# A change to a kernel

A Trainium2 kernel in raw Bass. Each change is traced through the code before it is run; then its result is given, and at the end why.

## The inputs

From the reference program:

~~~python
D_MODEL = 2048
BATCH = 1
SEQ = 256
DEPTH = 1
D_CONV = 512
N_CONV_GROUPS = 4
D_ATT = 1024
N_HEADS = 8
HEAD_DIM = 128
D_CFM = 512
N_CFM_GROUPS = 4
D_MIX = D_CONV + D_ATT + D_CFM
D_IN = 3 * D_CONV + 3 * D_ATT + 2 * D_CFM
SHORT_CONV_W = 3
CFM_CONV_W = 31
MOBA_BLOCK = 256
MOBA_TOPK = 3
Q_CHUNK = 64
N_GROUPS = 4
EXPERTS_PER_GROUP = 8
N_EXPERTS = N_GROUPS * EXPERTS_PER_GROUP
TOPK_IN_GROUP = 2
D_EXPERT = 512
ROW_BLOCK = 128
EPS = 1e-6
NEG = -1e30
kernel_name = 'hymba_parallel_conv_moba_conformer_hmoe'
_drawn_inputs = setup_inputs
def setup_inputs(seed: int = 0) -> dict:
    key = jax.random.key(seed)
    ks = jax.random.split(key, 20)
    L, D = DEPTH, D_MODEL
    def nrm(k, shape, scale):
        return jax.random.normal(k, shape, jnp.float32) * scale
    return {
        'x': nrm(ks[0], (BATCH, SEQ, D), 1.0),
        'norm1_g': 1.0 + nrm(ks[1], (L, D), 0.01),
        'w_in': nrm(ks[2], (L, D, D_IN), D ** -0.5),
        'conv_a_w': nrm(ks[3], (L, SHORT_CONV_W, D_CONV), SHORT_CONV_W ** -0.5),
        'conv_c_w': nrm(ks[4], (L, CFM_CONV_W, D_CFM), CFM_CONV_W ** -0.5),
        'conv_c_b': nrm(ks[5], (L, D_CFM), 0.01),
        'ln_c_g': 1.0 + nrm(ks[6], (L, D_CFM), 0.01),
        'ln_c_b': nrm(ks[7], (L, D_CFM), 0.01),
        'w_out': nrm(ks[8], (L, D_MIX, D), D_MIX ** -0.5),
        'norm2_g': 1.0 + nrm(ks[9], (L, D), 0.01),
        'router_g_w': nrm(ks[10], (L, D, N_GROUPS), D ** -0.5),
        'router_g_b': nrm(ks[11], (L, N_GROUPS), 0.01),
        'router_e_w': nrm(ks[12], (L, D, N_EXPERTS), D ** -0.5),
        'router_e_b': nrm(ks[13], (L, N_EXPERTS), 0.01),
        'w_gate': nrm(ks[14], (L, N_EXPERTS, D, D_EXPERT), D ** -0.5),
        'w_up': nrm(ks[15], (L, N_EXPERTS, D, D_EXPERT), D ** -0.5),
        'w_down': nrm(ks[16], (L, N_EXPERTS, D_EXPERT, D), D_EXPERT ** -0.5),
        'final_g': 1.0 + nrm(ks[17], (D,), 0.01),
    }
def setup_inputs(seed=0):
    import zlib
    import numpy as np
    out = dict(_drawn_inputs(seed))
    spreads = {}
    factors = {'norm1_g': 2.909,
     'conv_c_b': 3.441,
     'ln_c_g': 14.004,
     'ln_c_b': 49.054,
     'norm2_g': 3.218,
     'router_g_b': 8.883,
     'router_e_b': 19.693,
     'final_g': 180.779}
    for name, (base, spread) in spreads.items():
        noise = np.random.default_rng([zlib.crc32(name.encode()), seed]).standard_normal(out[name].shape)
        drawn = base * np.exp(spread * noise) if base else spread * noise
        out[name] = __import__('jax').numpy.asarray(drawn.astype(out[name].dtype))
    for name, factor in factors.items():
        out[name] = (out[name] * factor).astype(out[name].dtype)
    return out
~~~

## The kernel

This version passes the check below. Parts that the changes do not touch are left out, as marked.

~~~python
from contextlib import ExitStack
import concourse.bass as bass
from concourse import mybir
ALU = mybir.AluOpType
ACT = mybir.ActivationFunctionType
AX = mybir.AxisListType
F32 = mybir.dt.float32
F32R = mybir.dt.float32r
BF16 = mybir.dt.bfloat16
I32 = mybir.dt.int32
U32 = mybir.dt.uint32
P = 128
S = 256
T = S // P
D = 2048
C = D // P
NB = 512
J = NB // P
# ... lines 19 to 22 left out
E = GROUPS * PER_GROUP
SLOTS = 2 * S
W_ROWS = 64
OVER = SLOTS // W_ROWS - 1
HD = D // 2
EPS = 1e-6
STAGES = 4
CM = C // STAGES
# ... lines 31 to 39 left out
QUARTERS = 4
BLOCKS = D // NB
PIECES = 6
RING = 9
EARLY = 7
FIRST_LOADS = EARLY + 1
LENT_PIECE = 0
TURN = (7, 0, 8, 1, 2, 5, 6, 3, 4)
HALVED = (8, 9, 10, 11, 12, 13, 14)
CROWD_SLOTS = (0, 1, 5, 6, 7, 8)
FINAL_SLOT = 2
ROUND = 3
PIECE = C * NB // 2
PART = PIECE // 2
HC = C // 2
KEEP_ROUTE, KEEP_PICK = 20, 24
KEEP_START, KEEP_ROOT, KEEP_SPLIT = 48, 8, 6
# ... lines 57 to 63 stand in the diff
R_LG, R_LB = R_CB + 1, R_CB + 2
N_PAR = R_LB + 1
def hybrid_moe_program(nc, a, out):
    with ExitStack() as ctx:
        def sb(name, shape, dt=F32):
            return ctx.enter_context(nc.sbuf_tensor(name, shape, dt))
        def sem(name):
            return ctx.enter_context(nc.semaphore(name))
        x_tok = sb("x_tok", [P, T, D])
# ... lines 73 to 83 left out
        root_of = sb("root_of", [P, T, E + OVER])
        with ExitStack() as early:
            h_both = early.enter_context(nc.sbuf_tensor("h_both", [P, C * 2 * S], F32R))
            stage = [early.enter_context(nc.sbuf_tensor(f"stage{m}", [P, CW], F32)) for m in range(STAGES)]
            w_hi = [early.enter_context(nc.sbuf_tensor(f"w_hi{i}", [P, CW], F32R)) for i in range(PARTS)]
            w_lo = [early.enter_context(nc.sbuf_tensor(f"w_lo{i}", [P, CW], F32R)) for i in range(PARTS)]
        ring = [sb(f"ring{k}", [P, PIECE]) for k in range(EARLY)]
# ... lines 91 to 102 left out
        def u3(at, a_, b_, pat="p (a b) -> p a b"):
# ... lines 104 to 119 left out
        hiddenT = sb("hiddenT", [P, J * W_ROWS])
        gates_now = sb("gates_now", [P, T, P])
        gatesT = sb("gatesT", [P, T * P])
# ... lines 123 to 125 left out
        win_t = sb("win", [P, C * W_ROWS])
        win = win_t[:, :].rearrange("p (c n) -> p c n", c=C)
        xT = win_t[:, :].rearrange("p (t n) -> p t n", t=T)
        y_rows = sb("y_rows", [P, HD])
# ... lines 130 to 132 left out
        before = sb("before", [P, P])
# ... lines 134 to 145 left out
        index = sb("index", [P, T, 2, E + 1], BF16)
        s33 = sb("s33", [P, E + 1])
        rank = sb("rank", [P, T, E + OVER])
        gate_of = sb("gate_of", [P, T, E + OVER])
        masked = sb("masked", [P, T, E])
        root_row = sb("root_row", [P, 24])[:, 0:1]
        pos = sb("pos", [P, T, E])
# ... lines 153 to 155 left out
        sq_final = sb("sq_final", [P, T, D // NB])
        ramp = sb("ramp", [P, E])
# ... lines 158 to 168 left out
        final_w = ring[FINAL_SLOT][:, 0:D]
# ... lines 170 to 178 left out
        def turned_in(c):
            at, half = (4 + c % 4, c // 4) if c < 2 * CM else (4 + c // 2 % 4, c % 2)
# ... lines 181 to 183 left out
        bank = [ctx.enter_context(nc.psum_tensor(f"bank{i}", [P, NB], F32)) for i in range(8)]
# ... lines 185 to 247 left out
        y_act = sem("y_act")
# ... lines 249 to 265 left out
        pick_ready = sem("pick_ready")
        sorted_done = sem("sorted_done")
        sorted_dve = sem("sorted_dve")
        sorted_act = sem("sorted_act")
# ... lines 270 to 276 stand in the diff
        win_ready = sem("win_ready")
        silu_done = sem("silu_done")
        hidden_ready = sem("hidden_ready")
        turn_started = sem("turn_started")
# ... lines 281 to 286 stand in the diff
        gatesT_ready = sem("gatesT_ready")
# ... lines 288 to 305 stand in the diff
        stored = sem("stored")
        def col(i, n=1):
            return small[:, i:i + n]
        SS, MS, RT_, RSTD = col(0, 2), col(2, 2), col(4, 2), col(6, 2)
# ... lines 310 to 313 left out
        KOV, NONE = small[:, 52:52 + OVER], small[:, 52 + OVER:52 + 2 * OVER]
        UPPER = slice(W_ROWS, 2 * W_ROWS)
        LEFT, RIGHT = slice(0, HD), slice(HD, D)
        FINAL_PARTS = tuple((t, at) for t in range(T) for at in (LEFT, RIGHT))
# ... lines 318 to 325 left out
        def expert_pieces(e):
            gate, up, down = (a[n][0][bass.ds(e, 1)].rearrange("e (p x) n -> p (e x n)", p=P)
                              for n in ("w_gate", "w_up", "w_down"))
            half = [slice(h * PIECE, (h + 1) * PIECE) for h in range(2)]
            return [w[:, at] for at in half for w in (gate, up)] + [down[:, at] for at in half]
        HALF = (slice(0, PART), slice(PART, PIECE))
        def piece_at(e, k):
# ... lines 333 to 336 left out
            turn, at = divmod(n - FIRST_LOADS, RING)
            slot = TURN[at]
            return slot, 16 * (turn + 1 + (slot < EARLY) + sum(m <= n and TURN[m - FIRST_LOADS] == slot for m in HALVED))
        def slot_of(e, k):
            return piece_at(e, k)[0]
        def load(sp, b, chunks, first=0):
            for m, src in list(enumerate(chunks))[first:]:
                if not (isinstance(b, int) and b == 0):
                    sp.wait_ge(lo_made, chunk(4 * b + (m - 4)))
                dst = stage[m][:, :]
                if len(src.shape) == 3:
                    dst = dst.rearrange("p (c n) -> p c n", c=CM)
                sp.dma_start(dst, src).then_inc(w_loaded[m], 16)
        def split_hi(act, b, br, m):
# ... lines 351 to 353 left out
            nc.scalar.activation(w_hi[(br + m) % PARTS][:, :], stage[m][:, :], ACT.Copy).then_inc(hi_made, 1)
# ... lines 355 to 358 left out
                                    ALU.subtract).then_inc(lo_made, 1)
        def x_sorted_from(first):
            return sorted_rows[:, bass.ds(first, C * SLOTS)].rearrange("p (c n) -> p c n", c=C)[:, :, 0:W_ROWS]
        SCORE_BANK, TURN_BANK, OUT_BANK = (6, 7, 0, 1), (2, 3, 6, 7), (4, 5, 0, 1)
# ... lines 363 to 370 stand in the diff
        assert not {FINAL_SLOT, LEFT_SLOT, OUT_SLOT} & set(CROWD_SLOTS)
        IN_BANK, SECOND_BANK, FIRST_BACK = 0, 7, (1, 3, 6, 0)
        block = ctx.enter_context(nc.Block())
        @block.sync
        def _(sp):
            for t in range(T):
                for h in range(2):
                    at = slice(h * HD, (h + 1) * HD)
                    sp.dma_start(x_tok[:, t, at], a["x"][0, t * P:(t + 1) * P, at]).then_inc(x_loaded[t][h], 16)
# ... lines 380 to 384 left out
            for n, c0 in enumerate(FIRST_BLOCKS):
                load(sp, n, columns(w_in, c0), 0 if n else 1)
                if n == 0:
                    for row, src in ((R_WA, a["conv_a_w"][0]), (R_WC, a["conv_c_w"][0]), (R_CB, a["conv_c_b"]),
                                     (R_LG, a["ln_c_g"]), (R_LB, a["ln_c_b"])):
                        sp.dma_start(par[row:row + src.shape[0], :], src).then_inc(par_loaded, 16)
# ... lines 391 to 401 left out
            def load_piece(k, src):
                sp.dma_start(ring[k][:, :], src).then_inc(piece_loaded[k], 16)
            gate_first, up_first, gate_last, up_last, down_first, down_last = range(PIECES)
            first = expert_pieces(0)
# ... lines 406 to 417 left out
            def lend(h):
                sp.dma_start(lent_piece[:, HALF[h]], first[gate_first][:, HALF[h]]).then_inc(lent_loaded[h], 16)
# ... lines 420 to 427 left out
            def wait_used(e, k):
                if k < 2 * 2:
                    sp.wait_ge(in_used, QUARTERS * e + 2 * (k // 2) + 2)
                else:
                    sp.wait_ge(down_used, J * e + 2 * (k - 4) + 2)
            def load_next(e, k, slot, src):
                lead = k - RING
                wait_used(e + lead // PIECES, lead % PIECES)
                load_piece(slot, src[k])
            def load_half(e, k, src, h):
                slot, part = slot_of(e, k), HALF[h]
                sp.dma_start(ring[slot][:, part], src[k][:, part]).then_inc(piece_loaded[slot], 16)
# ... lines 440 to 452 left out
            sp.wait_ge(in_used, QUARTERS + 1)
            load_half(2, up_first, third, 0)
            load_half(2, gate_last, third, 0)
            sp.wait_ge(down_used, 2)
            load_piece(slot_of(2, up_last), third[up_last])
            sp.wait_ge(down_used, J)
            load_piece(slot_of(2, down_first), third[down_first])
            sp.wait_ge(in_used, QUARTERS + 2)
            load_half(2, up_first, third, 1)
            load_half(2, gate_last, third, 1)
            load_next(2, down_last, slot_of(2, down_last), third)
            sp.wait_ge(tables_ready, 1)
            flag = sp.value_load(over_i[0:1, OVER:OVER + 1], min_val=0, max_val=E)
            with sp.Fori(1, ROUNDS) as i:
                for r in range(ROUND):
                    e = i * ROUND + r
# ... lines 469 to 495 stand in the diff
            assert FINAL_SLOT not in [slot_of(E - 1, k) for k in range(PIECES)]
            assert FINAL_SLOT in [slot_of(E - 2, k) for k in range(PIECES)] and FINAL_SLOT not in CROWD_SLOTS
            sp.dma_start(final_w, a["final_g"].rearrange("(o d) -> o d", o=1).broadcast_to([P, D])).then_inc(fg_loaded, 16)
            def load_crowd(t, e):
                sp.wait_ge(down_used, J * t)
                for k, src in enumerate(expert_pieces(e)):
# ... lines 502 to 527 stand in the diff
            def link(ins):
                step[0] += 1
                ins.then_inc(pool_step, 1)
                pool.wait_ge(pool_step, step[0])
            pool.memset(warm[:, :], 1.0).then_inc(warm_set, 1)
            pool.memset(ones[:, :], 1.0).then_inc(consts, 1)
            link(pool.memset(ident[:, :], 0.0))
# ... lines 535 to 559 left out
            link(pool.memset(rw[:, :, GROUPS:GW], 0.0))
# ... lines 561 to 566 left out
                               scale.broadcast_to([P, C, E]), ALU.mult).then_inc(rw_ready, 1)
            pool.wait_ge(rw_ready, RW_STEPS)
            pool.wait_ge(turned, C // 2)
# ... lines 570 to 575 stand in the diff
            def link(ins):
                step[0] += 1
                ins.then_inc(act_step, 1)
                act.wait_ge(act_step, step[0])
            act.wait_ge(warm_set, 1)
            nc.scalar.activation(warm[:, :], warm[:, :], ACT.Sqrt).then_inc(warm_set, 1)
            act.wait_ge(warm_set, 2)
            for t in range(T):
                for h in range(2):
                    at = slice(h * HD, D - NB if t and h else (h + 1) * HD)
# ... lines 586 to 589 left out
                nc.scalar.activation(RT_[:, t:t + 1], MS[:, t:t + 1], ACT.Sqrt).then_inc(root, 1)
            def first_chunk_hi(c):
                at = slice(c * NB, (c + 1) * NB)
                nc.scalar.activation(w_hi[0][:, at], stage[0][:, at], ACT.Copy).then_inc(first_hi, 1)
            def turned_hi(ks):
                for k in ks:
                    act.wait_ge(turned, k + 1)
                    for c in (2 * k, 2 * k + 1):
                        nc.scalar.activation(hT_hi[:, c, :], turned_in(c), ACT.Copy, scale=g1[:, c:c + 1]).then_inc(turned_act, 1)
# ... lines 599 to 604 left out
            nc.scalar.activation(w_hi[0][:, 2 * NB:], stage[0][:, 2 * NB:], ACT.Copy).then_inc(hi_made, 1)
            turned_hi(range(1, 2))
            act.wait_ge(w_loaded[1], 16)
            for h in range(2):
                at = slice(h * 2 * NB, (h + 1) * 2 * NB)
                nc.scalar.activation(w_hi[1][:, at], stage[1][:, at], ACT.Copy).then_inc(hi_made if h else second_hi, 1)
# ... lines 611 to 622 left out
            def a_out():
                act.wait_ge(pads, 2)
                act.wait_ge(used, chunk(3))
                for j in range(J):
                    nc.scalar.activation(hcT[:, j, TAPS_C - 1:HCW], bank[j][:, S:], ACT.Copy).then_inc(proj_act, 1)
# ... lines 628 to 723 left out
            def root_of_tile(t):
                act.wait_ge(mean_sq, T + t + 1)
                nc.scalar.activation(RT_[:, t:t + 1], MS[:, t:t + 1], ACT.Sqrt).then_inc(root, 1)
# ... lines 727 to 731 left out
            nc.scalar.activation(xT[:, 1, 0:NB // 2], bank[5][:, 0:NB // 2], ACT.Copy).then_inc(xT_half, 1)
# ... lines 733 to 741 left out
            def window(t):
                first = act.value_load(start_i[0:1, bass.ds(t, 1)], min_val=0, max_val=SLOTS)
                nc.scalar.activation(win, x_sorted_from(first), ACT.Copy).then_inc(win_ready, 1)
            def silu_rows(t, at=IN_BANK):
                act.wait_ge(root_made, t + 1)
                act.wait_ge(in_used, QUARTERS * t + QUARTERS)
                nc.scalar.activation(silu_g[:, :], bank[at][0:W_ROWS, :], ACT.Silu,
                                     scale=root_row[0:W_ROWS, :]).then_inc(silu_done, 1)
            def turned_rows(t):
                act.wait_ge(gates_turned, t + 1)
                if not (isinstance(t, int) and t == 0):
                    act.wait_ge(scattered, RETURNS * t)
                nc.scalar.activation(gatesT[:, :], bank[4][:, 0:T * P], ACT.Copy).then_inc(gatesT_ready, 1)
                act.wait_ge(down_used, J * t + J)
                nc.scalar.activation(y_rows[:, 0:NB], bank[4][:, :], ACT.Copy).then_inc(y_act, 1)
# ... lines 757 to 776 left out
            with act.Fori(3, E - 1) as e:
                expert_act(e)
            def final_square(half, h, tile, done):
# ... lines 780 to 789 stand in the diff
            silu_j, gate_j = (r.rearrange("p (k j) -> p k j", j=J) for r in (silu_g[:, :], bank[IN_BANK][0:W_ROWS, :]))
            for z in range(2):
                js = slice(2 * z, 2 * z + 2)
                nc.scalar.activation(silu_j[:, :, js], gate_j[:, :, js], ACT.Silu,
                                     scale=root_row[0:W_ROWS, :]).then_inc(silu_done if z else silu_half, 1)
            act.wait_ge(gates_turned, e + 1)
# ... lines 796 to 808 stand in the diff
            def final_left(t, at):
                act.wait_ge(fin_scale, t + 1)
# ... lines 811 to 821 stand in the diff
                with act.Fori(E, E + OVER) as t:
                    expert_act(t)
                nc.scalar.activation(warm[:, :], warm[:, :], ACT.Sqrt)
# ... lines 825 to 833 stand in the diff
            def link(ins):
                step[0] += 1
                ins.then_inc(dve_step, 1)
                dve.wait_ge(dve_step, step[0])
# ... lines 838 to 840 left out
            link(V.tensor_tensor(SS[:, 0:1], sq_parts[:, 0, 0:1], sq_parts[:, 0, 1:2], ALU.add))
            V.tensor_scalar(MS[:, 0:1], SS[:, 0:1], 1.0 / D, EPS, ALU.mult, ALU.add).then_inc(mean_sq, 1)
            dve.wait_ge(root, 1)
            V.reciprocal(RSTD[:, 0:1], RT_[:, 0:1]).then_inc(rstd_made, 1)
# ... lines 845 to 856 left out
            V.tensor_scalar(h_tok[:, 0, :], x_tok[:, 0, :], RSTD[:, 0:1], None, ALU.mult).then_inc(h_ready, 1)
# ... lines 858 to 862 left out
            V.tensor_scalar(MS[:, 1:2], SS[:, 1:2], 1.0 / D, EPS, ALU.mult, ALU.add).then_inc(mean_sq, 1)
            dve.wait_ge(root, 2)
            V.reciprocal(RSTD[:, 1:2], RT_[:, 1:2]).then_inc(rstd_made, 1)
            dve.wait_ge(rstd_made, 2)
            scaled(slice(0, CM)).then_inc(h_quarter[0], 1)
# ... lines 868 to 871 left out
            scaled(slice(CM, 2 * CM)).then_inc(h_quarter[1], 1)
# ... lines 873 to 934 left out
            def xv_out(m):
                if m == 1:
# ... lines 937 to 943 left out
                    for i in range(TAPS_A):
                        for j in range(J):
# ... lines 946 to 948 left out
                            else:
                                dve.wait_ge(short_tap, (i - 1) * J + j + 1)
                                ins = V.scalar_tensor_tensor(tmpT[:, j, :], zT[:, j, i:i + S], w, tmpT[:, j, :],
# ... lines 952 to 969 left out
            for f in range(N_HALVES):
# ... lines 971 to 974 left out
                done = 1 + STAGES
# ... lines 976 to 1095 left out
            def mark_later(t):
                every = iota_row[:, 0:E + 1].unsqueeze(1).broadcast_to([P, 2, E + 1])
# ... lines 1098 to 1180 left out
            def by_choice(of, values):
                for t in range(T):
                    first, second = values(t)
# ... lines 1184 to 1194 left out
            left, start, mask, now = (over[:, i, :] for i in range(4))
# ... lines 1196 to 1233 left out
            def hidden_back(t):
                dve.wait_ge(hidden_turned, t + 1)
                V.tensor_copy(hiddenT[:, :], bank[2][:, 0:J * W_ROWS]).then_inc(hiddenT_ready, 1)
# ... lines 1237 to 1239 left out
            def upper_rows(t):
                dve.wait_ge(down_used, J * t + J)
                if not (isinstance(t, int) and t == 0):
                    dve.wait_ge(scattered, RETURNS * t)
                V.tensor_copy(y_rows[:, NB:HD], bank[5][:, :]).then_inc(y_dve, 1)
            dve.sem_inc(returned, RETURNS // 2)
# ... lines 1246 to 1274 left out
            def expert_dve(e):
# ... lines 1276 to 1279 left out
                return_rows(e - 1, 1, BACK_BANK)
# ... lines 1281 to 1284 left out
            hidden_rows(1, SECOND_BANK)
            return_rows(0, 1, FIRST_BACK)
            upper_rows(1)
            expert_dve(2)
# ... lines 1289 to 1307 stand in the diff
                dve.wait_ge(fin_root, t + 1)
                V.reciprocal(RSTD[:, t:t + 1], RT_[:, t:t + 1]).then_inc(fin_scale, 1)
                dve.wait_ge(fin_scale, t + 1)
            def scaled_out(t, at):
                return V.scalar_tensor_tensor(final_out[:, t, at], x_tok[:, t, at], RSTD[:, t:t + 1], final_w[:, at],
                                              ALU.mult, ALU.mult)
            e = E - 1
            made_gates(e)
            return_rows(e - 1, 0, BACK_BANK)
# ... lines 1317 to 1321 left out
            for z in range(2):
                js = slice(2 * z, 2 * z + 2)
# ... lines 1324 to 1327 left out
                V.scalar_tensor_tensor(hidden_j[:, :, js], up_j[:, :, js], root_row[UPPER, :], silu_j[:, :, js], ALU.mult,
                                       ALU.mult).then_inc(hidden_ready if z else hidden_half, 1)
            dve.wait_ge(turned_half, 1)
            V.tensor_copy(hiddenT[:, 0:2 * W_ROWS], bank[2][:, 0:2 * W_ROWS]).then_inc(hiddenT_half, 1)
# ... lines 1332 to 1367 stand in the diff
                    hidden_rows(t)
# ... lines 1369 to 1382 stand in the diff
            def keep(n):
                for i in range(n):
                    M.matmul(bank[0][:, 0:P], ones_b[:, :], before_b[:, :], start=True, stop=True)
            def turn(ks, t):
                for k in ks:
                    if k >= 4:
                        pe.wait_ge(turned_dve, k + 1)
                    for c in (2 * k, 2 * k + 1):
                        ins = M.transpose(turned_in(c)[:, t * P:(t + 1) * P], h_tok_c[:, t, c, :], ident[:, :])
# ... lines 1392 to 1423 left out
            def channels(b, br, banks, before_chunk=None):
                for m in range(STAGES):
                    if before_chunk is not None:
                        before_chunk(m)
                    hi, lo = parts(b, br, m)
# ... lines 1429 to 1432 left out
            def rows(b, br, banks, left_hi, left_lo, before_chunk=None, by_tile=None):
                for m in range(STAGES):
                    if before_chunk is not None:
                        before_chunk(m)
                    hi, lo = parts(b, br, m)
                    if by_tile is None or m < STAGES - 1:
                        order = [(i, t) for i in range(CM) for t in range(T)]
                    else:
                        order = [(i, t) for t in range(T) for i in range(CM)]
# ... lines 1442 to 1480 left out
            for f in range(N_HALVES):
# ... lines 1482 to 1496 left out
                def all_scores(m):
# ... lines 1498 to 1504 left out
                    for h in range(HALF_HEADS):
                        dst = bank[SCORE_BANK[h]]
# ... lines 1507 to 1522 left out
                for h in range(HALF_HEADS):
                    pe.wait_ge(probsT_ready, g + (h + 1))
                    dst, hd = bank[OUT_BANK[h]], slice(h * P, (h + 1) * P)
# ... lines 1526 to 1584 left out
            for t in range(T):
                dst = bank[4 + t][:, 0:E]
# ... lines 1587 to 1621 left out
            def gate_up(t, q, gate, up, rows_of, into=IN_BANK, part=range(C // QUARTERS)):
                half, dst = (q % 2) * PART, bank[into]
                for i in part:
                    c, at = q * (C // QUARTERS) + i, slice(half + i * NB, half + (i + 1) * NB)
                    M.matmul(dst[0:W_ROWS, :], rows_of[:, c, 0:W_ROWS], gate[:, at], start=(c == 0), stop=(c == C - 1))
                    ins = M.matmul(dst[UPPER, :], rows_of[:, c, 0:W_ROWS], up[:, at], start=(c == 0), stop=(c == C - 1))
                if part[-1] == C // QUARTERS - 1:
                    ins.then_inc(in_used, 1)
# ... lines 1630 to 1645 left out
            def down(t, first, last, arrived):
                pe.wait_ge(gatesT_ready, t + 1)
                pe.wait_ge(hiddenT_ready, t + 1)
                if not (isinstance(t, int) and t == 0):
                    pe.wait_ge(y_dve, t)
                for j in range(J):
                    arrived(j)
                    for n in range(2):
                        for upper in range(2):
                            at = (j % 2) * PART + (2 * upper + n) * NB
                            ins = M.matmul(bank[4 + n][upper * W_ROWS:(upper + 1) * W_ROWS, :],
                                           hiddenT[:, j * W_ROWS:(j + 1) * W_ROWS], (last if j >= 2 else first)[:, at:at + NB],
                                           start=(j == 0), stop=(j == J - 1))
                    ins.then_inc(down_used, 1)
            def scatter(t, h, banks, part=range(4)):
# ... lines 1661 to 1663 left out
                for n in (BACK_ORDER[i] for i in part):
                    rows_at = UPPER if n >= 2 else slice(0, W_ROWS)
# ... lines 1666 to 1670 left out
            def piece(e, k):
                return ring[slot_of(e, k)]
            def arrived_at(e, k, more=0):
                slot, count = piece_at(e, k)
                pe.wait_ge(piece_loaded[slot], more + count)
            def arrived_in(e, more=0):
                def arrived(q):
                    if q % 2 == 0:
                        arrived_at(e, q, more)
                        arrived_at(e, q + 1, more)
                return arrived
            def arrived_down(e, more=0):
                def arrived(j):
                    if j % 2 == 0:
                        arrived_at(e, 2 * 2 + j // 2, more)
                return arrived
# ... lines 1687 to 1728 left out
            pe.wait_ge(returned, RETURNS + RETURNS // 2)
            def expert(t, of, waits, arrived):
                pe.wait_ge(win_ready, t)
                waits(0)
                gate_up(t, 0, piece(of, 0), piece(of, 1), win)
                waits(1)
                gate_up(t, 1, piece(of, 0), piece(of, 1), win)
                turn_gates(t)
                banks_free(t - 1, 0)
                scatter(t - 1, 0, BACK_BANK)
                waits(2)
                gate_up(t, 2, piece(of, 2), piece(of, 3), win)
                waits(3)
                gate_up(t, 3, piece(of, 2), piece(of, 3), win)
                banks_free(t - 1, 1)
                scatter(t - 1, 1, BACK_BANK)
                turn_hidden(t)
                down(t, piece(of, 4), piece(of, 5), arrived)
            for e in range(2, ROUND):
                expert(e, e, arrived_in(e), arrived_down(e))
            pe.wait_ge(tables_ready, 1)
            flag = pe.value_load(over_i[0:1, OVER:OVER + 1], min_val=0, max_val=E)
            assert ROUND * PIECES % RING == 0 and len(TURN) == RING
            per_round = 16 * ROUND * PIECES // RING
            with pe.Fori(1, ROUNDS) as i:
# ... lines 1754 to 1761 stand in the diff
                scatter(e, h, BACK_BANK, part)
            e = E - 2
            pe.wait_ge(win_ready, e)
            last_quarter(e, 0)
            last_quarter(e, 1)
            turn_gates(e)
            back(e - 1, 0)
            last_quarter(e, 2)
# ... lines 1770 to 1776 stand in the diff
                    at = (j - 2 * z) * W_ROWS
# ... lines 1778 to 1825 stand in the diff
                    banks_free(t, 0)
                    slots = [ring[k] for k in CROWD_SLOTS]
                    for q in range(QUARTERS):
# ... lines 1829 to 1831 left out
                        gate_up(t, q, slots[q // 2 * 2], slots[q // 2 * 2 + 1], win)
                    turn_gates(t)
                    turn_hidden(t)
                    down(t, slots[4], slots[5], lambda j: pe.wait_ge(crowd_loaded[4 + j // 2], 16 * t - 16 * (E - 1)))
# ... lines 1836 to 1854 left out
~~~

## The check

Each version is built for the chip and then run in the instruction-level simulator with its race detector on. The run must end, and the outputs must be finite and agree with the reference within bounds. A version can fail by a data race, a semaphore race, a deadlock, NaN or inf, wrong values, a read of memory that it has not written, or a refusal by the build. The simulator fills memory that was never written with NaN and refuses most reads of bytes that still belong to an earlier tile.

## Change 1, to the kernel above

~~~diff
--- before.py
+++ after.py
@@ -57,7 +57,10 @@
 GW = 8
 RW = GW + E
 RETURNS = 2 * BLOCKS
-ROUNDS = (E - 1) // ROUND
+ROUNDS = (E - 1) // ROUND - 1
+LATE = 3
+STORES, FIN_READY = 6, 3
+NH = NB // 2
 assert MOE_BLOCK0 % 3 == 0 and PARTS == 3 and C % STAGES == 0
 R_WA, R_WC = 0, TAPS_A
 R_CB = R_WC + TAPS_C
@@ -270,7 +273,8 @@
         tables_ready = sem("tables_ready")
         piece_loaded = [sem(f"piece_loaded{k}") for k in range(RING)]
         crowd_loaded = [sem(f"crowd_loaded{k}") for k in range(PIECES)]
-        last_in = [[sem(f"last_in{e}_{q}") for q in range(QUARTERS)] for e in range(2)]
+        last_in = [[sem(f"last_in{e}_{q}") for q in range(QUARTERS)] for e in range(LATE)]
+        last_part = sem("last_part")
         last_loaded = [sem(f"last_loaded{j}") for j in range(J)]
         in_used = sem("in_used")
         down_used = sem("down_used")
@@ -281,6 +285,9 @@
         hidden_turned = sem("hidden_turned")
         hiddenT_ready = sem("hiddenT_ready")
         y_dve = sem("y_dve")
+        y_third = sem("y_third")
+        left_made = sem("left_made")
+        fin_spare = sem("fin_spare")
         fg_loaded = sem("fg_loaded")
         gates_made = sem("gates_made")
         gates_turned = sem("gates_turned")
@@ -288,18 +295,12 @@
         scattered = sem("scattered")
         returned = sem("returned")
         fin_squared = sem("fin_squared")
-        crowd_step = sem("crowd_step")
-        crowd_squared = sem("crowd_squared")
         silu_half = sem("silu_half")
         hidden_half = sem("hidden_half")
         turned_half = sem("turned_half")
         hiddenT_half = sem("hiddenT_half")
         fin_scale = sem("fin_scale")
         fin_left = sem("fin_left")
-        crowd_ms = sem("crowd_ms")
-        crowd_root = sem("crowd_root")
-        crowd_ready = sem("crowd_ready")
-        crowd_stored = sem("crowd_stored")
         fin_ms = sem("fin_ms")
         fin_root = sem("fin_root")
         fin_ready = sem("fin_ready")
@@ -363,8 +364,12 @@
         SORT_BANK, GROUP = (1, 3, 6, 2, 7, 5), 4
         MEAN_BANK, VAR_BANK, MIXED_BANK = 6, 2, (2, 0)
         BACK_BANK, BACK_ORDER = (1, 3, 6, 7), (0, 2, 1, 3)
-        LAST_BANK = (BACK_BANK, (0, 2, 4, 5))
-        LAST_ORDER = tuple((h, tile) for h in range(T) for tile in range(2))
+        EIGHTH = (slice(PART, PART + PART // 2), slice(PART + PART // 2, PIECE))
+        LAST_BANK = (BACK_BANK, (2, 4), (5, 1))
+        DOWN_BANK = (4, 5, 0)
+        LAST_ORDER = tuple((h, n) for h in range(T) for n in range(2))
+        THIRD_ORDER, FOURTH_ORDER = (tuple((h, n) for h in range(T)) for n in (2, 3))
+        RETURN_ORDER = LAST_ORDER + THIRD_ORDER + FOURTH_ORDER
         SQUARES_SLOT, LEFT_SLOT, OUT_SLOT = 0, 3, 4
         left_scaled, final_out = (ring[k][:, 0:T * n].rearrange("p (t n) -> p t n", t=T)
                                   for k, n in ((LEFT_SLOT, HD), (OUT_SLOT, D)))
@@ -469,27 +474,38 @@
                     src = expert_pieces(e)
                     for k in range(PIECES):
                         load_next(e, k, slot_of(ROUND + r, k), src)
-            assert ROUNDS * ROUND == E - 2
+            assert ROUNDS * ROUND == E - 2 - LATE
+            for e in range(ROUNDS * ROUND, E - LATE):
+                src = expert_pieces(e)
+                for k in range(PIECES):
+                    load_next(e, k, slot_of(e, k), src)
             def load_by_halves(e, src):
                 for first in (gate_first, gate_last):
                     for k in (first, first + 1):
                         wait_used(e + (k - RING) // PIECES, (k - RING) % PIECES)
                     for h in range(2):
                         for k in (first, first + 1):
-                            sp.dma_start(ring[slot_of(e, k)][:, HALF[h]], src[k][:, HALF[h]]).then_inc(
-                                last_in[e - (E - 2)][first + h], 16)
-            src = expert_pieces(E - 2)
-            load_by_halves(E - 2, src)
-            for k in (down_first, down_last):
-                load_next(E - 2, k, slot_of(E - 2, k), src)
+                            slot, q = slot_of(e, k), first + h
+                            at = EIGHTH[0] if (e, q) == (E - 1, QUARTERS - 1) else HALF[h]
+                            sp.dma_start(ring[slot][:, at], src[k][:, at]).then_inc(last_in[e - (E - LATE)][q], 16)
+            for e in range(E - LATE, E - 1):
+                src = expert_pieces(e)
+                load_by_halves(e, src)
+                for k in (down_first, down_last):
+                    load_next(e, k, slot_of(e, k), src)
             src = expert_pieces(E - 1)
             load_by_halves(E - 1, src)
+            for k in (gate_last, up_last):
+                sp.dma_start(ring[slot_of(E - 1, k)][:, EIGHTH[1]], src[k][:, EIGHTH[1]]).then_inc(last_part, 16)
             wait_used(E - 2, 2)
-            for half in range(2):
+            def load_down(k, cols, done):
+                dst, piece = (w.rearrange("p (x n) -> p x n", x=2)[:, :, cols] for w in (ring[slot_of(E - 1, k)][:, :], src[k]))
+                sp.dma_start(dst, piece).then_inc(done, 16)
+            for k in (down_first, down_last):
+                load_down(k, LEFT, last_loaded[k - down_first])
+            for q in (2, 3):
                 for k in (down_first, down_last):
-                    dst, piece = ring[slot_of(E - 1, k)][:, :], src[k]
-                    dst, piece = (w.rearrange("p (x n) -> p x n", x=2)[:, :, half * HD:(half + 1) * HD] for w in (dst, piece))
-                    sp.dma_start(dst, piece).then_inc(last_loaded[2 * half + k - down_first], 16)
+                    load_down(k, slice(q * NB, (q + 1) * NB), last_loaded[q])
             for k in range(PIECES):
                 if slot_of(E - 2, k) == FINAL_SLOT:
                     wait_used(E - 2, k)
@@ -502,26 +518,25 @@
                     sp.dma_start(ring[CROWD_SLOTS[k]][:, :], src).then_inc(crowd_loaded[k], 16)
             def store(t, at, done):
                 sp.dma_start(out[t * P:(t + 1) * P, at], final_out[:, t, at]).then_inc(done, 16)
+            for i in range(2):
+                sp.wait_ge(fin_ready, i + 1)
+                store(0, slice(HD + i * NB, HD + (i + 1) * NB), stored)
+                sp.wait_ge(fin_spare, i + 1)
+                store(0, slice(i * NB, (i + 1) * NB), stored)
             sp.wait_ge(fin_left, 1)
-            store(0, slice(0, NB), stored)
-            sp.wait_ge(fin_ready, 2)
-            store(0, RIGHT, stored)
-            sp.wait_ge(fin_left, 2)
-            store(0, slice(NB, HD), stored)
-            sp.wait_ge(fin_left, 3)
             store(1, LEFT, stored)
             sp.wait_ge(fin_ready, 3)
             store(1, RIGHT, stored)
             with sp.If(flag > 0):
-                sp.wait_ge(stored, 16 * 5)
+                sp.wait_ge(stored, 16 * STORES)
                 with sp.Fori(E, E + OVER) as t:
                     e = sp.value_load(over_i[0:1, bass.ds(t - E, 1)], min_val=0, max_val=E - 1)
                     load_crowd(t, e)
                 for i, (t, at) in enumerate(FINAL_PARTS):
-                    sp.wait_ge(crowd_ready, i + 1)
-                    store(t, at, crowd_stored)
-                sp.wait_ge(crowd_stored, 16 * len(FINAL_PARTS))
-            sp.wait_ge(stored, 16 * 5)
+                    sp.wait_ge(fin_ready, FIN_READY + i + 1)
+                    store(t, at, stored)
+                sp.wait_ge(stored, 16 * (STORES + len(FINAL_PARTS)))
+            sp.wait_ge(stored, 16 * STORES)
         @block.gpsimd
         def _(pool):
             step = [0]
@@ -570,6 +585,16 @@
             pool.wait_ge(par_turned, 1)
             pool.memset(zT[:, :, 0:TAPS_A - 1], 0.0).then_inc(pads, 1)
             pool.memset(hcT[:, :, 0:TAPS_C - 1], 0.0).then_inc(pads, 1)
+            LAST_RETURN = RETURNS // 2 + RETURNS * (E - 1)
+            pool.wait_ge(fg_loaded, 16)
+            for t in range(T):
+                pool.wait_ge(returned, LAST_RETURN + 2 * t + 2)
+                pool.tensor_tensor(left_scaled[:, t, :], x_tok[:, t, LEFT], final_w[:, LEFT], ALU.mult).then_inc(left_made, 1)
+            pool.wait_ge(left_made, 1)
+            pool.wait_ge(fin_scale, 1)
+            for i in range(2):
+                at = slice(i * NB, (i + 1) * NB)
+                pool.tensor_scalar(final_out[:, 0, at], left_scaled[:, 0, at], RSTD[:, 0:1], None, ALU.mult).then_inc(fin_spare, 1)
         @block.scalar
         def _(act):
             step = [0]
@@ -780,10 +805,10 @@
                 n = 2 * half + tile
                 nc.scalar.activation(ring[SQUARES_SLOT][:, (BLOCKS * h + n) * NB:(BLOCKS * h + n + 1) * NB], x_tok[:, h, n * NB:(n + 1) * NB], ACT.Square,
                                      accum_out=sq_final[:, h, n:n + 1]).then_inc(done, 1)
-            def last_squares(half, order):
-                for h, tile in order:
-                    act.wait_ge(returned, RETURNS * (E - 1) + RETURNS // 2 + 4 * half + 2 * h + tile + 1)
-                    final_square(half, h, tile, fin_squared)
+            def last_squares(order):
+                for h, n in order:
+                    act.wait_ge(returned, RETURNS // 2 + RETURNS * (E - 1) + RETURN_ORDER.index((h, n)) + 1)
+                    final_square(n // 2, h, n % 2, fin_squared)
             e = E - 1
             act.wait_ge(root_made, e + 1)
             act.wait_ge(in_used, QUARTERS * e + QUARTERS)
@@ -796,13 +821,13 @@
             act.wait_ge(scattered, RETURNS * e)
             nc.scalar.activation(gatesT[:, :], bank[4][:, 0:T * P], ACT.Copy).then_inc(gatesT_ready, 1)
             act.wait_ge(down_used, J * e + 2)
-            nc.scalar.activation(y_rows[:, 0:NB], bank[4][:, :], ACT.Copy).then_inc(y_act, 1)
+            nc.scalar.activation(y_rows[:, 0:NB], bank[DOWN_BANK[0]][:, :], ACT.Copy).then_inc(y_act, 1)
             nc.scalar.activation(warm[:, :], warm[:, :], ACT.Sqrt)
-            last_squares(0, LAST_ORDER[0:2])
-            act.wait_ge(down_used, J * e + J)
-            nc.scalar.activation(y_rows[:, NB:HD], bank[5][:, :], ACT.Copy).then_inc(y_dve, 1)
-            last_squares(0, LAST_ORDER[2:])
-            last_squares(1, LAST_ORDER[0:2])
+            act.wait_ge(down_used, J * e + 3)
+            nc.scalar.activation(y_rows[:, NB:NB + NH], bank[DOWN_BANK[1]][:, 0:NH], ACT.Copy).then_inc(y_third, 1)
+            last_squares(LAST_ORDER)
+            last_squares(THIRD_ORDER)
+            last_squares(FOURTH_ORDER[0:1])
             def final_root(t):
                 act.wait_ge(fin_ms, t + 1)
                 nc.scalar.activation(RT_[:, t:t + 1], MS[:, t:t + 1], ACT.Sqrt).then_inc(fin_root, 1)
@@ -811,11 +836,9 @@
                 nc.scalar.activation(final_out[:, t, at], left_scaled[:, t, at], ACT.Copy, scale=RSTD[:, t:t + 1]).then_inc(
                     fin_left, 1)
             final_root(0)
-            last_squares(1, LAST_ORDER[2:3])
-            final_left(0, slice(0, NB))
-            last_squares(1, LAST_ORDER[3:])
-            final_left(0, slice(NB, HD))
+            last_squares(FOURTH_ORDER[1:])
             final_root(1)
+            act.wait_ge(left_made, 2)
             final_left(1, LEFT)
             with act.If(flag > 0):
                 window(E)
@@ -825,9 +848,9 @@
                 act.wait_ge(returned, RETURNS * (E + OVER) + RETURNS // 2)
                 for half in range(2):
                     for h, tile in LAST_ORDER:
-                        final_square(half, h, tile, crowd_squared)
-                act.wait_ge(crowd_ms, 1)
-                nc.scalar.activation(RT_, MS, ACT.Sqrt).then_inc(crowd_root, 1)
+                        final_square(half, h, tile, fin_squared)
+                act.wait_ge(fin_ms, T + 1)
+                nc.scalar.activation(RT_, MS, ACT.Sqrt).then_inc(fin_root, 1)
         @block.vector
         def _(dve):
             step = [0]
@@ -1289,19 +1312,14 @@
             flag = dve.value_load(over_i[0:1, OVER:OVER + 1], min_val=0, max_val=E)
             with dve.Fori(3, E - 1) as e:
                 expert_dve(e)
-            def last_returns(half, part=range(4)):
-                for i in part:
-                    h, tile = LAST_ORDER[i]
-                    n = 2 * half + tile
-                    dve.wait_ge(scattered, RETURNS * (E - 1) + 4 * half + i + 1)
+            def last_returns(banks, order):
+                for at_bank, (h, n) in zip(banks, order):
+                    dve.wait_ge(scattered, RETURNS * (E - 1) + RETURN_ORDER.index((h, n)) + 1)
                     at = x_tok[:, h, n * NB:(n + 1) * NB]
-                    V.scalar_tensor_tensor(at, bank[LAST_BANK[half][i]][:, :], gate_of[:, h, E - 1:E], at, ALU.mult,
+                    V.scalar_tensor_tensor(at, bank[at_bank][:, :], gate_of[:, h, E - 1:E], at, ALU.mult,
                                            ALU.add).then_inc(returned, 1)
-            def scale_left(t):
-                dve.wait_ge(returned, RETURNS // 2 + RETURNS * (E - 1) + 2 * t + 2)
-                V.tensor_tensor(left_scaled[:, t, :], x_tok[:, t, LEFT], final_w[:, LEFT], ALU.mult)
             def final_mean(t):
-                dve.wait_ge(fin_squared, 2 * t + 6)
+                dve.wait_ge(fin_squared, RETURNS - 1 + t)
                 link(V.tensor_reduce(SS[:, t:t + 1], sq_final[:, t, :], AX.X, ALU.add))
                 V.tensor_scalar(MS[:, t:t + 1], SS[:, t:t + 1], 1.0 / D, EPS, ALU.mult, ALU.add).then_inc(fin_ms, 1)
             def final_scale(t):
@@ -1332,36 +1350,31 @@
             dve.wait_ge(hidden_turned, e + 1)
             V.tensor_copy(hiddenT[:, 2 * W_ROWS:], bank[5][:, 0:2 * W_ROWS]).then_inc(hiddenT_ready, 1)
             return_rows(e - 1, 1, BACK_BANK, range(2, 4))
-            last_returns(0)
+            last_returns(LAST_BANK[0], LAST_ORDER)
+            last_returns(LAST_BANK[1], THIRD_ORDER)
+            dve.wait_ge(down_used, J * e + J)
+            V.tensor_copy(y_rows[:, NB + NH:HD], bank[DOWN_BANK[2]][:, 0:NH]).then_inc(y_dve, 1)
+            last_returns(LAST_BANK[2], FOURTH_ORDER)
+            final_mean(0)
+            final_scale(0)
             dve.wait_ge(fg_loaded, 16)
-            scale_left(0)
-            scale_left(1)
-            last_returns(1, range(0, 3))
-            final_mean(0)
-            last_returns(1, range(3, 4))
-            final_scale(0)
-            for lo in (HD, HD + NB):
-                scaled_out(0, slice(lo, lo + NB)).then_inc(fin_ready, 1)
+            scaled_out(0, slice(HD, HD + NB)).then_inc(fin_ready, 1)
             final_mean(1)
+            scaled_out(0, slice(HD + NB, D)).then_inc(fin_ready, 1)
             final_scale(1)
             scaled_out(1, RIGHT).then_inc(fin_ready, 1)
-            crowd_steps = [0]
-            def crowd_link(ins):
-                crowd_steps[0] += 1
-                ins.then_inc(crowd_step, 1)
-                dve.wait_ge(crowd_step, crowd_steps[0])
             with dve.If(flag > 0):
                 mask, now, kept = crowd_mask[:, :], crowd_now[:, :, :], crowd_kept[:, :]
                 for i in range(OVER):
-                    crowd_link(V.tensor_scalar(mask, ramp[:, :], KOV[:, i:i + 1], None, ALU.is_equal))
+                    link(V.tensor_scalar(mask, ramp[:, :], KOV[:, i:i + 1], None, ALU.is_equal))
                     every = mask.unsqueeze(1).broadcast_to([P, T, E])
-                    crowd_link(V.tensor_tensor(now, pos[:, :, :], every, ALU.mult))
-                    crowd_link(V.tensor_reduce(kept, now, AX.X, ALU.add))
+                    link(V.tensor_tensor(now, pos[:, :, :], every, ALU.mult))
+                    link(V.tensor_reduce(kept, now, AX.X, ALU.add))
                     V.tensor_scalar(rank[:, :, E + i], kept, starts[:, E + i:E + i + 1], None, ALU.subtract)
-                    crowd_link(V.tensor_tensor(now, gate_of[:, :, 0:E], every, ALU.mult))
-                    crowd_link(V.tensor_reduce(gate_of[:, :, E + i], now, AX.X, ALU.add))
-                    crowd_link(V.tensor_tensor(now, root_of[:, :, 0:E], every, ALU.mult))
-                    crowd_link(V.tensor_reduce(root_of[:, :, E + i], now, AX.X, ALU.add))
+                    link(V.tensor_tensor(now, gate_of[:, :, 0:E], every, ALU.mult))
+                    link(V.tensor_reduce(gate_of[:, :, E + i], now, AX.X, ALU.add))
+                    link(V.tensor_tensor(now, root_of[:, :, 0:E], every, ALU.mult))
+                    link(V.tensor_reduce(root_of[:, :, E + i], now, AX.X, ALU.add))
                 with dve.Fori(E, E + OVER) as t:
                     made_gates(t)
                     made_roots(t)
@@ -1369,14 +1382,14 @@
                     upper_rows(t)
                     return_rows(t, 0, BACK_BANK)
                     return_rows(t, 1, BACK_BANK)
-                dve.wait_ge(crowd_squared, RETURNS)
-                crowd_link(V.tensor_reduce(SS, sq_final[:, :, :], AX.X, ALU.add))
-                V.tensor_scalar(MS, SS, 1.0 / D, EPS, ALU.mult, ALU.add).then_inc(crowd_ms, 1)
-                dve.wait_ge(crowd_root, 1)
-                crowd_link(V.reciprocal(RSTD, RT_))
-                dve.wait_ge(stored, 16 * 5)
+                dve.wait_ge(fin_squared, 2 * RETURNS)
+                link(V.tensor_reduce(SS, sq_final[:, :, :], AX.X, ALU.add))
+                V.tensor_scalar(MS, SS, 1.0 / D, EPS, ALU.mult, ALU.add).then_inc(fin_ms, 1)
+                dve.wait_ge(fin_root, T + 1)
+                link(V.reciprocal(RSTD, RT_))
+                dve.wait_ge(stored, 16 * STORES)
                 for t, at in FINAL_PARTS:
-                    scaled_out(t, at).then_inc(crowd_ready, 1)
+                    scaled_out(t, at).then_inc(fin_ready, 1)
         @block.tensor
         def _(pe):
             M = nc.tensor
@@ -1754,8 +1767,13 @@
                 for r in range(ROUND):
                     of, more = ROUND + r, i * per_round - per_round
                     expert(i * ROUND + r, of, arrived_in(of, more), arrived_down(of, more))
+            for e in range(ROUNDS * ROUND, E - LATE):
+                expert(e, e, arrived_in(e), arrived_down(e))
+            def arrived_quarter(e):
+                return lambda q: pe.wait_ge(last_in[e - (E - LATE)][q], 2 * 16)
+            expert(E - LATE, E - LATE, arrived_quarter(E - LATE), arrived_down(E - LATE))
             def last_quarter(e, q):
-                pe.wait_ge(last_in[e - (E - 2)][q], 2 * 16)
+                arrived_quarter(e)(q)
                 gate_up(e, q, piece(e, q // 2 * 2), piece(e, q // 2 * 2 + 1), win)
             def back(e, h, part=range(4)):
                 banks_free(e, h)
@@ -1770,7 +1788,7 @@
             last_quarter(e, 3)
             back(e - 1, 1)
             turn_hidden(e)
-            down(e, piece(e, 4), piece(e, 5), arrived_down(e))
+            down(e, piece(e, 4), piece(e, 5), arrived_down(e, -16))
             def last_turn(z):
                 pe.wait_ge(hidden_ready if z else hidden_half, E if z else 1)
                 for j in range(2 * z, 2 * z + 2):
@@ -1778,48 +1796,72 @@
                     ins = M.transpose(bank[5 if z else 2][:, at:at + W_ROWS],
                                       hidden[:, :].rearrange("p (k j) -> p j k", j=J)[:, j, :], ident[0:W_ROWS, 0:W_ROWS])
                 ins.then_inc(hidden_turned if z else turned_half, 1)
-            def last_down(half, j):
+            def last_left(j):
                 if j % 2 == 0:
-                    pe.wait_ge(last_loaded[2 * half + j // 2], 16)
+                    pe.wait_ge(last_loaded[j // 2], 16)
                 weights = piece(E - 1, 5 if j >= 2 else 4)
                 for tile in range(2):
-                    at = (j % 2) * PART + (2 * half + tile) * NB
-                    ins = M.matmul(bank[4 + half][tile * W_ROWS:(tile + 1) * W_ROWS, :],
+                    at = (j % 2) * PART + tile * NB
+                    ins = M.matmul(bank[DOWN_BANK[0]][tile * W_ROWS:(tile + 1) * W_ROWS, :],
                                    hiddenT[:, j * W_ROWS:(j + 1) * W_ROWS], weights[:, at:at + NB],
                                    start=(j == 0), stop=(j == J - 1))
                 if j == J - 1:
-                    ins.then_inc(down_used, J // 2)
-            def last_scatter(half):
-                pe.wait_ge(y_dve if half else y_act, E)
-                for i, (h, tile) in enumerate(LAST_ORDER):
+                    ins.then_inc(down_used, 2)
+            def last_down(q):
+                pe.wait_ge(last_loaded[q], 2 * 16)
+                for j in range(J):
+                    weights = piece(E - 1, 5 if j >= 2 else 4)
+                    for tile in range(2):
+                        at = (j % 2) * PART + q * NB + tile * NH
+                        ins = M.matmul(bank[DOWN_BANK[q - 1]][tile * W_ROWS:(tile + 1) * W_ROWS, 0:NH],
+                                       hiddenT[:, j * W_ROWS:(j + 1) * W_ROWS], weights[:, at:at + NH],
+                                       start=(j == 0), stop=(j == J - 1))
+                ins.then_inc(down_used, 1)
+            def scatter_left():
+                pe.wait_ge(y_act, E)
+                for at, (h, n) in zip(LAST_BANK[0], LAST_ORDER):
+                    rows_at = UPPER if n else slice(0, W_ROWS)
+                    M.matmul(bank[at][:, :], gatesT[rows_at, h * P:(h + 1) * P], y_rows[rows_at, 0:NB],
+                             start=True, stop=True).then_inc(scattered, 1)
+            def scatter_quarter(q, h):
+                y_at = NB + (q - 2) * NH
+                for tile in range(2):
                     rows_at = UPPER if tile else slice(0, W_ROWS)
-                    M.matmul(bank[LAST_BANK[half][i]][:, :], gatesT[rows_at, h * P:(h + 1) * P],
-                             y_rows[rows_at, half * NB:(half + 1) * NB], start=True, stop=True).then_inc(scattered, 1)
+                    ins = M.matmul(bank[LAST_BANK[q - 1][h]][:, tile * NH:(tile + 1) * NH], gatesT[rows_at, h * P:(h + 1) * P],
+                                   y_rows[rows_at, y_at:y_at + NH], start=True, stop=True)
+                ins.then_inc(scattered, 1)
             e = E - 1
             pe.wait_ge(win_ready, e)
             last_quarter(e, 0)
             back(e - 1, 0)
             last_quarter(e, 1)
             turn_gates(e)
+            back(e - 1, 1, range(0, 2))
             last_quarter(e, 2)
-            back(e - 1, 1, range(0, 2))
-            last_quarter(e, 3)
+            for i in range(2):
+                pe.wait_ge(last_part if i else last_in[LATE - 1][QUARTERS - 1], 2 * 16)
+                gate_up(e, 3, piece(e, 2), piece(e, 3), win, part=range(2 * i, 2 * i + 2))
             back(e - 1, 1, range(2, 4))
             last_turn(0)
             last_turn(1)
             pe.wait_ge(gatesT_ready, E)
             pe.wait_ge(hiddenT_half, 1)
-            last_down(0, 0)
-            last_down(0, 1)
+            last_left(0)
+            last_left(1)
             pe.wait_ge(hiddenT_ready, E)
-            last_down(0, 2)
-            last_down(0, 3)
-            last_down(1, 0)
+            last_left(2)
+            last_left(3)
+            last_down(2)
             banks_free(E - 1, 0)
-            last_scatter(0)
-            for j in range(1, J):
-                last_down(1, j)
-            last_scatter(1)
+            scatter_left()
+            pe.wait_ge(y_third, 1)
+            for h in range(T):
+                scatter_quarter(2, h)
+            last_down(3)
+            pe.wait_ge(y_dve, E)
+            pe.wait_ge(returned, RETURNS // 2 + RETURNS * (E - 1) + 1)
+            for h in range(T):
+                scatter_quarter(3, h)
             with pe.If(flag > 0):
                 with pe.Fori(E, E + OVER) as t:
                     pe.wait_ge(win_ready, t)
~~~

### Trace

1. The diff in order.
   - Constants: `ROUNDS` loses one, `LATE = 3`, `STORES = 6`, `FIN_READY = 3`, `NH = 256`.
   - Semaphores: `last_in` has 3 rows; `last_part`, `y_third`, `left_made`, `fin_spare` are new; six `crowd_*` are gone.
   - Banks: `LAST_BANK = (BACK_BANK, (2, 4), (5, 1))`, `DOWN_BANK = (4, 5, 0)`, new orders and `EIGHTH`.
   - SP: experts 27 and 28 are unrolled, 29 to 31 load by halves, 31 has eighths and down columns by quarter; six stores.
   - Pool: writes `left_scaled` and `final_out[:, 0, LEFT]`.
   - ACT: `y_third` copy, new square order. DVE: the last `y_rows` quarter, shared `link`.
   - PE: `last_left`, `last_down(q)`, `scatter_left`, `scatter_quarter`, and an earlier `back(e - 1, 1, range(0, 2))`.

2. Do the loops cover all experts? `E = 32`, so `ROUNDS = 31 // 3 - 1 = 9`, and 27 = 32 - 2 - 3. Fori covers experts 3 to 26; 27 and 28 are unrolled; 29, 30 and 31 follow. Every expert appears once on SP and PE.

3. Are the ring counts right once expert 29 leaves `piece_loaded`? For n = 6e + k the turn is `divmod(n - 8, 9)`. Expert 29 k0..5 takes slots 2, 5, 6, 3, 4, 7. Its first four go to `last_in[0]`; its down pieces use slots 4 and 7, whose counts lose nothing. Expert 30 takes 0, 8, 1, 2, 5, 6. Slots 5 and 6 each miss one 16 from expert 29, matched by `arrived_down(e, -16)`. Expert 31 takes 3, 4, 7, 0, 8, 1. `FINAL_SLOT` 2 is not among them.

4. Do the slot reuses wait? Expert 31 k0 and k1 wait for (29,3) and (29,4), slots 3 and 4; k2 for (29,5), slot 7; k3 for (30,0), slot 0. `wait_used(E - 2, 2)` asks `in_used >= 124`, the end of all gate/up reads of expert 30, covering slots 8 and 1.

5. Are the eighths consistent? `PART = 2048`, so they are 2048:3072 and 3072:4096. `gate_up` q = 3 reads 2048 + 512i; i = 0, 1 after `last_in[2][3] >= 32`, i = 2, 3 after `last_part >= 32`. `in_used` moves only when `part[-1] == 3`. Down columns 0:1024 go to `last_loaded[0]` and `[1]` (16 each), then 1024:1536 and 1536:2048 to `[2]` and `[3]` (32 each). The waits of 16 and 2 * 16 are full totals.

6. Can the counters of expert 31 deadlock? `down_used` is 124, then 126 after `last_left(3)`, 127 after q = 2, 128 after q = 3. ACT waits 126 and 127, DVE 128. `scattered` runs 249..252 left, 253 and 254 third, 255 and 256 fourth, the indices of `RETURN_ORDER`. DVE takes 253 and 254 before waiting for 128, and PE issues the third scatters before `last_down(3)`. No cycle.

7. Are reused banks free of readers on other engines? Bank 5: DVE copies hidden from it, and PE has waited `hiddenT_ready >= E` before `last_down(2)`; ACT then reads it before `y_third`, which PE waits for before scattering there. Bank 0: `hidden_ready >= E` follows the last gate/up reads. Bank 2 is released by `hiddenT_half`, bank 4 by `y_act`, and bank 1 by `returned >= 253`, the first last return. `y_rows` columns are rewritten after the previous scatters reached 248. Each cross-engine reuse closes.

8. What about writes of one engine into one bank? `scatter_quarter` loops `for tile in range(2)` with `rows_at = UPPER if tile else slice(0, W_ROWS)`. Tile 0 contracts SBUF partitions 0..63 and writes `bank[...][:, 0:256]`; tile 1 contracts 64..127 and writes `[:, 256:512]` of the same bank, all 128 output partitions. For q = 2, h = 0 both go to bank 2; h = 1 both to bank 4; q = 3 uses banks 5 and 1. These are two row tiles, each K = 64.
   The only increment, `ins.then_inc(scattered, 1)`, follows the pair, and no wait stands between the two. The Trainium skill, in "PSUM — Partial Sum Buffer", says different row tiles may not access one PSUM bank at the same time, that software must synchronise them, and that such writes in one bank and quadrant raise a collision even at disjoint columns, from 4 fp32 columns up. Here there are 256. In "TensorE: Matmul & The Clock Gate" it says matmuls on different row groups run concurrently, starting about 4 ns apart. In-order completion does not separate them.

9. Does the same hazard sit in the other new matmuls? `scatter_left` alternates row tiles but gives each a bank: 1, 3, 6, 7. `last_left` and `last_down` contract all 128 partitions and split only output partitions, which are column tiles and may share a bank. Adjacent `scatter_quarter` calls for h = 0 and h = 1 use different banks. The unordered pair is only inside `scatter_quarter`. Values are not at stake from flags: each matmul has `start=True, stop=True`, and the second clears bits, not the first's data.

10. Is the Pool tail ordered? `LAST_RETURN = 4 + 8 * 31 = 252`; waits of 254 and 256 match left tiles 0 and 1. Slot 3 was the gate piece of expert 31, already consumed. Its own reread follows `left_made >= 1` on the same partitions, and RSTD follows `fin_scale >= 1`. ACT waits `left_made >= 2`. All operands are fp32 SBUF, legal for GpSimd.

11. Do the final counts agree? Seven squares include (0,3), so `final_mean(0)` waits 7 and `final_mean(1)` waits 8; ACT takes `final_root(0)` between them. `fin_ready` reaches 3, stores are 4 + 2 = 6. Crowd values continue at `fin_squared` 16, `fin_ms` 3, `fin_root` 3, `fin_ready` 4..7, `stored` 160. The crowd rewrites `x_tok` only after the six stores, which follow Pool's and ACT's reads. The shared `link` count was already used after the dynamic loop by `final_mean`.

12. Loads, counters and cross-engine reuses close. The remaining fault is the row-tile pair in `scatter_quarter`, met on every run, first in bank 2. It should be reported as a PSUM bank conflict if the check models row-tile overlap; otherwise the numbers would come out right. The forecast is a bank conflict, with real doubt about its detection.

Verdict before the run: it fails with a data race (chance of passing: 49 in 100).

### Result

The version failed with a data race.

~~~text
PsumBankConflict: PSUM bank conflict (core 0): PE WRITE(bank2) and the earlier PE WRITE(bank2) both use PSUM bank 2, partitions 0-31, and nothing orders them: the earlier instruction is PE instruction #4067 and engine PE is only synchronized with PE instructions through #4062. PSUM collision: two Tensor Engine matmuls from different row tiles (stationary operands at SBUF partitions 0 and 64, tiling mode 64x128) write the same PSUM bank quadrant (partitions 0-127 and 0-127) without ordering. The PE array runs different row tiles of one tiling mode concurrently; on trn2 this is NRT error 1004 (PSUM_COLLISION) at 4 or more fp32 columns per matmul and silently wrong sums at 1-2 columns.
Prior Instruction I-6515 :  PE Matmult wait:S[y_third]>=1 out=[dt.float32@bank2_set:[[512, 128], [1, 256]]] in=[dt.float32@y_rows_set+512:[[1024, 64], [1, 256]], dt.float32@gatesT_set:[[256, 64], [1, 128]]] start_tensor_calc=True stop_tensor_calc=True tile_size=(64, 128) tile_position=(0, 0) 
Current Instruction I-6516 :  PE Matmult out=[dt.float32@bank2_set+256:[[512, 128], [1, 256]]] in=[dt.float32@y_rows_set+66048:[[1024, 64], [1, 256]], dt.float32@gatesT_set+16384:[[256, 64], [1, 128]]] start_tensor_calc=True stop_tensor_calc=True tile_size=(64, 128) tile_position=(64, 0)  update:S[scattered]++1
~~~

## Trying a fix

Step 8 found it: I-6515 and I-6516 are tile 0 and tile 1 of `scatter_quarter(2, 0)` in bank 2. A repair must put tile 0's completion before tile 1's start, in all four calls; a wait keeps the banks and the `scattered` count unchanged.

~~~diff
--- before.py
+++ after.py
@@ -287,4 +287,5 @@
         y_dve = sem("y_dve")
         y_third = sem("y_third")
+        quarter_tile = sem("quarter_tile")
         left_made = sem("left_made")
         fin_spare = sem("fin_spare")
@@ -1830,4 +1831,7 @@
                     ins = M.matmul(bank[LAST_BANK[q - 1][h]][:, tile * NH:(tile + 1) * NH], gatesT[rows_at, h * P:(h + 1) * P],
                                    y_rows[rows_at, y_at:y_at + NH], start=True, stop=True)
+                    if tile == 0:
+                        ins.then_inc(quarter_tile, 1)
+                        pe.wait_ge(quarter_tile, T * (q - 2) + h + 1)
                 ins.then_inc(scattered, 1)
             e = E - 1
~~~

The count runs 1 to 4 over the calls (2,0), (2,1), (3,0), (3,1), and each wait asks only for a matmul already issued, so it cannot deadlock. `scattered` still rises once per pair. The change adds one semaphore to a total that is partly left out, which looks affordable. A fault hidden in the new tail is the larger risk, though its other bank handovers trace closed. Chance of passing: 84 in 100.

The patched version passed the check.

The pass confirms the cause. The patched version was not run on a chip. The patch cures the fault: each `quarter_tile` wait puts tile 0's completion before tile 1. The try's "must" is too strict: a bank of its own for each row tile, as in `scatter_left`, would also remove the conflict. The patch gives up the overlap inside each pair, and each wait at `h` = 0 also holds back `h` = 1, whose bank differs. The forecast's "trace closed" rests partly on left-out lines, such as the body of `banks_free`.

## Why change 1 failed

Row tiles of one tiling mode run concurrently, so they may not write one bank quadrant unordered. The message gives this rule; the Trainium skill's page "PSUM — Partial Sum Buffer" states the same one and leaves the ordering to software. Before the change, `last_scatter` gave each matmul of a half its own bank, 1, 3, 6, 7 or 0, 2, 4, 5.

A chip would be harmed: at 256 fp32 columns both give error 1004.

The trace in hindsight. Step 8 decided it, with the right pair, bank and rule. One attribution in it is false: it has the page say that such writes collide "even at disjoint columns". The page measures disjoint columns for pairs of different engines; for row tiles it says one bank and quadrant, with error 1004 from 4 fp32 columns per matmul. The message supplies the disjoint case: 0:256 and 256:512. The result settles the doubt in step 12, "if the check models row-tile overlap". Step 7 rests in part on left-out lines, such as the body of `banks_free`. The printed counts 124, 126, 127, 128, 253, 254, 256 and 160 recount correctly. No second fault was named, and the patched version showed none.

To carry over. When a change lets matmuls from different row tiles of one tiling mode (here stationary operands at SBUF partitions 0 and 64) write the same quadrant of one PSUM bank, look for a completion wait between them even if their columns are disjoint, since program order on the Tensor engine does not separate row tiles.
